# A change to a kernel

A Trainium2 kernel in Tile for eight cores. Each change is traced through the code before it is run; then its result is given, and at the end why.

## The inputs

From the reference program:

~~~python
D_MODEL = 1024
BATCH = 1
SEQ = 1024
DEPTH = 1
CHUNK = 64
HEAD_DIM = 64
PLE_DIM = 256
EPS = 1e-6
A_HEADS = 8
A_KV_HEADS = 2
A_GROUP = A_HEADS // A_KV_HEADS
A_WINDOW = 128
A_BAND_CHUNKS = A_WINDOW // CHUNK
A_WIDTH = A_HEADS * HEAD_DIM
A_QKV = (A_HEADS + 2 * A_KV_HEADS) * HEAD_DIM
B_HEADS = 16
B_HEAD_DIM = 64
B_WIDTH = B_HEADS * B_HEAD_DIM
B_GROUPS = 2
B_STATE = 128
B_CONV = 4
B_XBC = B_WIDTH + 2 * B_GROUPS * B_STATE
B_IN = B_WIDTH + B_XBC + B_HEADS
C_HEADS = 8
C_WIDTH = C_HEADS * HEAD_DIM
C_LEFT_CHUNKS = 8
C_BAND_CHUNKS = C_LEFT_CHUNKS + 1
C_REL_FUTURE = CHUNK - 1
C_REL_PAST = 256
C_REL_SIZE = C_REL_FUTURE + C_REL_PAST + 1
C_QKV = 3 * C_WIDTH
MIX_WIDTH = A_WIDTH + B_WIDTH + C_WIDTH
IN_WIDTH = A_QKV + B_IN + C_QKV
PEER_HEADS = 8
PEER_KEYS = 128
PEER_EXPERTS = PEER_KEYS * PEER_KEYS
PEER_KEY_DIM = 256
PEER_TOPK = 16
PEER_TOKEN_BLOCK = 128
kernel_name = "hybrid_stream_swa_ssd_chunkrel_peer"
~~~

The reference program's inputs, by name, type and shape, before any split over the cores:

~~~text
x: bfloat16 [1, 1024, 1024]
p: bfloat16 [1, 1, 1024, 256]
mix_norm: bfloat16 [1, 1024]
w_in: bfloat16 [1, 1024, 4880]
a_q_norm: bfloat16 [1, 64]
a_k_norm: bfloat16 [1, 64]
a_sinks: bfloat16 [1, 8]
a_out_norm: bfloat16 [1, 512]
b_conv_w: bfloat16 [1, 4, 1536]
b_conv_b: bfloat16 [1, 1536]
b_dt_bias: bfloat16 [1, 16]
b_a_log: bfloat16 [1, 16]
b_d: bfloat16 [1, 16]
b_out_norm: bfloat16 [1, 1024]
c_q_norm: bfloat16 [1, 64]
c_k_norm: bfloat16 [1, 64]
c_rel_bias: bfloat16 [1, 8, 320]
c_out_norm: bfloat16 [1, 512]
w_out: bfloat16 [1, 2048, 1024]
ffn_norm: bfloat16 [1, 1024]
peer_w_query: bfloat16 [1, 1024, 2048]
peer_sub_keys: bfloat16 [1, 8, 2, 128, 128]
peer_u: bfloat16 [1, 16384, 1024]
peer_v: bfloat16 [1, 16384, 1024]
ple_norm: bfloat16 [1, 1024]
ple_w_gate: bfloat16 [1, 1024, 1024]
ple_w_proj: bfloat16 [1, 256, 1024]
~~~

## The kernel

This version passes the check below. Parts that the changes do not touch are left out, as marked.

~~~python
import numpy as np
import concourse.bass as bass
from concourse import mybir
BF = mybir.dt.bfloat16
F32 = mybir.dt.float32
I32 = mybir.dt.int32
ACT = mybir.ActivationFunctionType
OP = mybir.AluOpType
AX = mybir.AxisListType
RG = [list(range(8))]
EPS = 1e-6
NEG = -30000.0
DUMP = None
def input_shard_spec():
    e = ("core_a", "core_b", "hbm")
    return {
        "p": (None, None, e, None),
        "a_sinks": (None, e),
        "b_dt_bias": (None, e),
        "b_a_log": (None, e),
        "b_d": (None, e),
        "c_rel_bias": (None, e, None),
        "peer_u": (None, e, None),
        "peer_v": (None, e, None),
    }
def _const_tables():
    m = np.arange(128)[:, None]
    c = np.arange(128)[None, :]
    f = lambda a: np.asarray(a, np.float32) * np.ones((128, 1), np.float32)
    ident = f(m == c)
    anti = f(m + c == 127)
    gt = f(m > c)
    le = f(m <= c)
    causal = f(np.where(c >= m, 0.0, NEG))
    ones = f(np.ones((128, 128)))
    blk = f((m // 64) == (c // 64))
    sel0 = f(c < 64)
    sel1 = f(c >= 64)
    iota = f(c)
    d0 = -np.abs(c - m).astype(np.float32)
    d1 = -np.abs(c - m + 128).astype(np.float32)
    msk0 = np.where((m >= 64) & (c < 64), NEG, 0.0)
    msk1 = np.where((m >= 64) & (c < 64), 0.0, NEG)
    c2 = np.arange(256)[None, :]
    wsel = f(c2 == 112 + m % 16)
    tabs = [ident, anti, gt, le, causal, ones, blk, sel0, sel1, iota, f(d0), f(d1), f(msk0), f(msk1), wsel[:, 0:128], wsel[:, 128:256]]
    return np.concatenate(tabs, axis=1).astype(np.float32)
def kernel(tc, ins, outs):
    nc = tc.nc
    V, S, G, T = nc.vector, nc.scalar, nc.gpsimd, nc.tensor
    out = outs[0]
    pid = nc.sync.partition_id()
    hi = pid // 4
    def dump(name, ap):
        if DUMP is not None and name in DUMP:
            d = nc.dram_tensor("dump_" + name, list(ap.shape), ap.dtype)
            nc.sync.dma_start(out=d[tuple(slice(None) for _ in ap.shape)], in_=ap)
    def bc(ap, axis, n):
        a = ap.unsqueeze(axis)
        sh = list(a.shape)
        sh[axis] = n
        return a.broadcast_to(sh)
    import contextlib
    es = contextlib.ExitStack()
    big = es.enter_context(tc.sbuf_pool(name="big", bufs=1))
    small = es.enter_context(tc.sbuf_pool(name="small", bufs=1))
    ps = es.enter_context(tc.psum_pool(name="ps", bufs=1))
    KB = 1024
    regions = {}
    def at(off, shape, dtype, name, bufs=1):
        return big.tile(shape, dtype, name=name, offset=int(off), bufs=bufs)
    class Bump:
        def __init__(self, lo, hi_):
            self.p, self.hi = lo, hi_
        def take(self, shape, dtype, bufs=1):
            n = int(np.prod(shape[1:])) * (2 if dtype == BF else 4)
            n = (n + 31) // 32 * 32
            o = self.p
            self.p += n * bufs
            assert self.p <= self.hi, (self.p, self.hi)
            return o
        def __call__(self, shape, dtype, name, bufs=1):
            return big.tile(shape, dtype, name=name, offset=self.take(shape, dtype, bufs), bufs=bufs)
        def ring(self, shape, dtype, name, bufs):
            o = self.take(shape, dtype, bufs)
            return lambda: big.tile(shape, dtype, name=name, offset=o, bufs=bufs)
    def p1(name):
        return ps.tile([128, 512], F32, name=name, tag="p1", bufs=4)
    def p2(name):
        return ps.tile([128, 1024], F32, name=name, tag="p2", bufs=2)
    NLE = "natural_log_exp_and_others"
    ET = mybir.EngineType
    mixs = contextlib.ExitStack()
    mixs.enter_context(tc.manual_schedule(engines={ET.Activation, ET.Pool, ET.SP}))
    ctab = small.tile([128, 16, 128], BF, name="ctab")
    cd = nc.inline_tensor(_const_tables(), name="ctab_dram")
    gmix = small.tile([128, 8], BF, name="gmix")
    G.dma_start(out=gmix[:], in_=ins["mix_norm"][0].rearrange("(k p) -> p k", p=128))
    G.dma_start(out=ctab[:].rearrange("p a b -> p (a b)"), in_=cd[:, :])
    ident, anti, gtm, lem, caus, ones, blk, sel0, sel1, iota = (ctab[:, i, :] for i in range(10))
    sels = [sel0, sel1]
    dist, amsk = ctab[:, 10:12, :], ctab[:, 12:14, :]
    eps_t = small.tile([128, 1], F32, name="eps_t")
    V.memset(eps_t[:], EPS)
    one_f = small.tile([1, 1], F32, name="one_f")
    V.memset(one_f[:], 1.0)
    onesm = small.tile([128, 128], BF, name="onesm")
    V.memset(onesm[:], 1.0)
    UT = at(0, [128, 8, 2048], BF, "UT")
    wO = at(64 * KB, [128, 8, 2, 1024], BF, "wO")
    mr = Bump(32 * KB, 64 * KB)
    mr2 = Bump(96 * KB, 128 * KB)
    mr3 = Bump(160 * KB, 184 * KB)
    def fixed(off, shape, dtype, name, bufs):
        return lambda: at(off, shape, dtype, name, bufs)
    f_sq = fixed(172 * KB, [128, 1024], BF, "sq", 2)
    f_qkr = fixed(176 * KB, [128, 1024], F32, "qkr", 2)
    f_P = mr.ring([128, 912], BF, "P", 2)
    f_PT = mr.ring([128, 7, 128], BF, "PT", 2)
    f_On = mr.ring([128, 128], BF, "On", 2)
    f_t1 = mr2.ring([128, 4, 128], F32, "t1", 2)
    xT = at(128 * KB, [128, 8, 1024], BF, "xT")
    wB = at(144 * KB, [128, 8, 768], BF, "wB")
# ... lines 124 to 126 left out
    def ldx(k):
        nc.sync.dma_start_transpose(out=xT[:, k, :], in_=x2[:, 128 * k:128 * k + 128])
    def wslice(dst, off, n):
        nc.sync.dma_start(out=dst, in_=wi[:, :, bass.ds(off, n)])
# ... lines 131 to 144 left out
    def colvec(name, src, n):
        t = small.tile([128, n], BF, name=name)
        G.dma_start(out=t[:], in_=src.rearrange("(k p) -> p k", p=128))
        return t
    cw = small.tile([128, 3, 4], BF, name="cw")
    cb = small.tile([128, 3], BF, name="cb")
# ... lines 151 to 156 left out
    gq = small.tile([128, 2], BF, name="gq")
# ... lines 158 to 160 left out
    hb = small.tile([128, 8], BF, name="hb")
# ... lines 162 to 167 left out
    slope = small.tile([128, 1], F32, name="slope")
# ... lines 169 to 173 left out
    fdr = nc.dram_tensor("fdr", [1, 576], BF)
    G.dma_start(out=fdr[:, :], in_=fext[:])
    HC = mr2([128, 5, 128], BF, "HC")
# ... lines 177 to 180 left out
    relc = small.tile([128, 1], BF, name="relc")
# ... lines 182 to 185 left out
    goac = small.tile([128, 8], BF, name="goac")
# ... lines 187 to 192 left out
    def cbuf(nm):
        t = mr([128, 1056], BF, nm)
        G.memset(t[:, 0:3], 0.0)
        return t
    xp, bp, cp = cbuf("xp"), cbuf("bp"), cbuf("cp")
    knA, knC = (mr([128, 1024], BF, "kn%d" % j) for j in range(2))
    wod = ins["w_out"][0]
    nc.sync.dma_start(out=wO[:, :, 0, :], in_=wod[512:1536, :].rearrange("(r p) d -> p r d", p=128))
    nc.sync.dma_start(out=wO[0:64, :, 1, :], in_=wod[0:512, :].rearrange("(r p) d -> p r d", p=64))
    nc.sync.dma_start(out=wO[64:128, :, 1, :], in_=wod[1536:2048, :].rearrange("(r p) d -> p r d", p=64))
    xown = small.tile([128, 1024], BF, name="xown")
    nc.sync.dma_start(out=xown[:], in_=x2[bass.ds(pid * 128, 128), :])
    U = ins["peer_u"][0]
    for k in range(8):
        nc.sync.dma_start_transpose(out=UT[:, k, :], in_=U[:, 128 * k:128 * k + 128])
    skT = small.tile([128, 16, 128], BF, name="skT")
# ... lines 209 to 215 left out
    G.memset(xd[:, :, 1, 0:64], 0.0)
    S.preload_act_table_set(NLE)
    dg = mr2([128, 12, 128], BF, "dg")
    ddg = small.tile([128, 128], BF, name="ddg")
    raw = {}
    ssx = p2("ssx")
    xpp = p2("xpp")
    bpp = [p1("bpp%d" % n) for n in range(2)]
    def proj(o, g, n, k):
        T.matmul(o, wB[:, k, 128 * g:128 * g + 128], xT[:, k, 512 * n:512 * n + 512], start=k == 0, stop=k == 7)
    for k in range(8):
        sq = f_sq()
        S.activation(sq[:], xT[:, k, :], ACT.Square)
        V.tensor_scalar(xT[:, k, :], xT[:, k, :], gmix[:, k:k + 1], None, OP.mult)
        for n in range(2):
            proj(xpp[:, 512 * n:512 * n + 512], 3, n, k)
        for n in range(2):
            proj(bpp[n][:], 4, n, k)
        for n in range(2):
            T.matmul(ssx[:, 512 * n:512 * n + 512], onesm[:], sq[:, 512 * n:512 * n + 512], start=k == 0, stop=k == 7)
    rB = mr([128, 1024], F32, "rB")
    for n in range(2):
        cl = slice(512 * n, 512 * n + 512)
        S.activation(rB[:, cl], ssx[:, cl], ACT.Ln, bias=eps_t[:], scale=1.0 / 1024)
        S.activation(rB[:, cl], rB[:, cl], ACT.Exp, scale=-0.5)
    gqf = small.tile([128, 2], F32, name="gqf")
    V.tensor_scalar(gqf[:, 0:1], gq[:, 0:1], 0.125, None, OP.mult)
    V.tensor_copy(gqf[:, 1:2], gq[:, 1:2])
    cbf = small.tile([128, 3], F32, name="cbf")
    V.tensor_copy(cbf[:], cb[:])
    hbf = small.tile([128, 8], F32, name="hbf")
    V.tensor_copy(hbf[:, 0:6], hb[:, 0:6])
    for i in range(3):
        for k in range(4):
            V.tensor_scalar(dg[:, 4 * i + k, :], ident, cw[:, i, k:k + 1], None, OP.mult)
    V.tensor_scalar(ddg[:], ident, hbf[:, 5:6], None, OP.mult)
    BA = small.tile([128, 2, 128], BF, name="BA")
    V.scalar_tensor_tensor(BA[:], dist, slope[:], amsk, OP.mult, OP.add)
    sinkc = small.tile([128, 1], BF, name="sinkc")
    V.tensor_copy(sinkc[:], hb[:, 4:5])
    identf = small.tile([128, 128], F32, name="identf")
    V.tensor_copy(identf[:], ident)
    qk_off = mr.p
    QQ, KK, zz = (mr([128, 1024], BF, nm) for nm in ("QQ", "KK", "zz"))
    def pgroup(dst, off, g):
        for n in range(2):
            pp = p1("proj")
            for k in range(8):
                proj(pp[:], g, n, k)
            V.tensor_tensor(dst[:, off + 512 * n:off + 512 * n + 512], pp[:], rB[:, 512 * n:512 * n + 512], OP.mult)
    for n in range(2):
        V.tensor_tensor(xp[:, 3 + 512 * n:515 + 512 * n], xpp[:, 512 * n:512 * n + 512], rB[:, 512 * n:512 * n + 512], OP.mult)
    for n in range(2):
        V.tensor_tensor(bp[:, 3 + 512 * n:515 + 512 * n], bpp[n][:], rB[:, 512 * n:512 * n + 512], OP.mult)
    pgroup(QQ, 0, 0)
    pgroup(KK, 0, 1)
    rTp = p1("rTp")
    for j in range(8):
        T.matmul(rTp[:, j:j + 1], rB[0:1, 128 * j:128 * j + 128], one_f[:], start=True, stop=True)
    rT = small.tile([128, 8], F32, name="rT")
    V.tensor_copy(rT[:], rTp[:, 0:8])
    def qknorm(i, src):
        sq = f_sq()
        sp = p2("qks")
        rr = f_qkr()
        for n in range(2):
            cl = slice(512 * n, 512 * n + 512)
            V.tensor_tensor(sq[:, cl], src[:, cl], src[:, cl], OP.mult)
            T.matmul(sp[:, cl], blk, sq[:, cl], start=True, stop=True)
            S.activation(rr[:, cl], sp[:, cl], ACT.Ln, bias=eps_t[:], scale=1.0 / 64)
            S.activation(rr[:, cl], rr[:, cl], ACT.Exp, scale=-0.5)
        for n in range(2):
            cl = slice(512 * n, 512 * n + 512)
            if i == 0:
                V.scalar_tensor_tensor(qn[:, cl], src[:, cl], gqf[:, i:i + 1], rr[:, cl], OP.mult, OP.mult)
            else:
                for j, t in enumerate((knA, knC)):
                    hp = slice(64 * j, 64 * j + 64)
                    V.scalar_tensor_tensor(t[hp, cl], src[hp, cl], gqf[hp, 1:2], rr[hp, cl], OP.mult, OP.mult)
    qn = mr([128, 1024], BF, "qn")
    VV = mr([128, 8, 128], BF, "VV")
    dtr = small.tile([128, 8, 2], F32, name="dtr")
    def vproj(j0):
        nj = min(3, 8 - j0)
        vp = p1("vp")
        vpv = vp[:, 0:390].rearrange("p (a b) -> p a b", a=3)
        for j in range(nj):
            for k in range(8):
                T.matmul(vpv[:, j, :], xT[:, k, 128 * (j0 + j):128 * (j0 + j) + 128], wV[:, k, :],
                         start=k == 0, stop=k == 7)
        rbc = rT[:, j0:j0 + nj]
        V.tensor_tensor(VV[:, j0:j0 + nj, :], vpv[:, 0:nj, 0:128], bc(rbc, 2, 128), OP.mult)
        V.tensor_tensor(dtr[:, j0:j0 + nj, :], vpv[:, 0:nj, 128:130], bc(rbc, 2, 2), OP.mult)
# ... lines 309 to 312 left out
    vproj(6)
    V.tensor_tensor(dtr[:], dtr[:], bc(hbf[:, 0:2], 1, 8), OP.add)
    ta = small.tile([128, 8, 2], F32, name="ta")
    V.tensor_scalar(ta[:], dtr[:], -1.0, None, OP.mult)
    V.tensor_tensor(ta[:], dtr[:], ta[:], OP.min)
    S.activation(ta[:], ta[:], ACT.Exp)
    S.activation(ta[:], ta[:], ACT.Ln, bias=1.0)
    dt = small.tile([128, 8, 2], F32, name="dt")
    V.scalar_tensor_tensor(dt[:], dtr[:], 0.0, ta[:], OP.max, OP.add)
    av = small.tile([128, 2], F32, name="av")
    S.activation(av[:], hbf[:, 2:4], ACT.Exp)
    da = small.tile([128, 2, 8], F32, name="da")
    V.scalar_tensor_tensor(da[:].rearrange("p h c -> p c h"), dt[:], -1.0, bc(av[:], 1, 8), OP.mult, OP.mult)
    dah = small.tile([128, 2, 8], BF, name="dah")
    dal = small.tile([128, 2, 8], BF, name="dal")
# ... lines 328 to 330 left out
    R = mr3([128, 2, 2, 8, 128], BF, "Rhl")
# ... lines 332 to 334 left out
    YA = mr2([128, 8, 128], BF, "YA")
    YB = mr2([128, 8, 128], BF, "YB")
    nmA = small.tile([128, 8], F32, name="nmA")
    nmC = small.tile([128, 8], F32, name="nmC")
    z2 = small.tile([128, 8, 2], F32, name="z2")
    rz = small.tile([128, 8, 2], F32, name="rz")
    Obk = {}
    def attn1(t):
        q0 = 128 * t
        qs = slice(q0, q0 + 128)
        lo = 0 if t > 0 else 128
        nk = min(t, 4) + 1
        k0 = 128 * (t - nk + 1)
        w = 128 * nk
        n0 = min(512, w)
        s = p2("s")
        T.matmul(s[:, 0:n0], qn[:, qs], knC[:, k0:k0 + n0], start=True, stop=False)
        if w > 512:
            T.matmul(s[:, 512:w], qn[:, qs], knC[:, k0 + 512:k0 + w], start=True, stop=False)
        for j in range(nk):
            T.matmul(s[:, 128 * j:128 * j + 128], HC[:, nk - 1 - j, :], anti, start=False, stop=j == min(3, nk - 1))
        T.matmul(s[:, 640 + lo:896], qn[:, qs], knA[:, q0 - 128 + lo:q0 + 128], start=w <= 512, stop=False)
        T.matmul(s[:, 896:897], ident, sinkc[:], start=False, stop=False)
        if t > 0:
            T.matmul(s[:, 640:768], BA[:, 1, :], ident, start=False, stop=False)
        T.matmul(s[:, 768:896], BA[:, 0, :], ident, start=False, stop=True)
        V.tensor_reduce(nmC[:, t:t + 1], s[:, 0:w], AX.X, OP.max, negate=True)
        V.tensor_reduce(nmA[:, t:t + 1], s[:, 640 + lo:897], AX.X, OP.max, negate=True)
        P = f_P()
        S.activation(P[:, 0:w], s[:, 0:w], ACT.Exp, bias=nmC[:, t:t + 1], accum_out=z2[:, t, 1:2])
        S.activation(P[:, 640 + lo:897], s[:, 640 + lo:897], ACT.Exp, bias=nmA[:, t:t + 1], accum_out=z2[:, t, 0:1])
        return P
    def attn2(t, P):
        lo = 0 if t > 0 else 128
        nk = min(t, 4) + 1
        V.reciprocal(rz[:, t, :], z2[:, t, :])
        pt = ps.tile([128, 7, 128], BF, name="pt", tag="p1", bufs=4)
        PT = f_PT()
        for j in range(nk):
            T.transpose(pt[:, j, :], P[:, 128 * j:128 * j + 128], ident)
        for j in range(5 + lo // 128, 7):
            T.transpose(pt[:, j, :], P[:, 128 * j:128 * j + 128], ident)
# ... lines 377 to 381 left out
    def attn3(t, PT):
# ... lines 383 to 386 left out
        O = Obk[0][:, 128 * (t % 2):128 * (t % 2) + 128]
        OT = Obk[0][:, 256:512].bitcast(BF)
# ... lines 389 to 396 left out
    def attn4(t, On, OT):
        T.transpose(OT[:, 128 * (t % 2):128 * (t % 2) + 128], On[:], ident)
        if t % 2 == 1:
            S.activation(YA[:, t - 1:t + 1, :], OT[:, 0:256].rearrange("p (a b) -> p a b", a=2), ACT.Copy)
    def conv(i, src, t):
        for n in range(2):
            cpz = p1("conv")
            for k in range(4):
                T.matmul(cpz[:], dg[:, 4 * i + k, :], src[:, 512 * n + k:512 * n + k + 512],
                         start=k == 0, stop=k == 3)
            S.activation(t[:, 512 * n:512 * n + 512], cpz[:], ACT.Silu, bias=cbf[:, i:i + 1])
    X, Bm, Cm = (mr2([128, 1024], BF, "sil%d" % i) for i in range(3))
    sz = mr2([128, 1024], BF, "sz")
    dte = small.tile([128, 2, 2, 8], F32, name="dte")
# ... lines 411 to 416 left out
    def bsteps():
        tot = p1("tot")
        T.matmul(tot[:, 0:16], gtm, dah[:].rearrange("p h c -> p (h c)"), start=True, stop=False)
        T.matmul(tot[:, 0:16], gtm, dal[:].rearrange("p h c -> p (h c)"), start=False, stop=True)
        T.matmul(tot[:, 16:32], ones, dah[:].rearrange("p h c -> p (h c)"), start=True, stop=False)
        T.matmul(tot[:, 16:32], ones, dal[:].rearrange("p h c -> p (h c)"), start=False, stop=True)
        S.activation(dte[:].rearrange("p a h c -> p (a h c)"), tot[:, 0:32], ACT.Exp)
        xtp = ps.tile([128, 1024], BF, name="xtp", tag="p1", bufs=4)
        for c in range(8):
            T.transpose(xtp[:, 128 * c:128 * c + 128], X[:, 128 * c:128 * c + 128], ident)
        btp = ps.tile([128, 1024], BF, name="btp", tag="p1", bufs=4)
        for c in range(8):
            T.transpose(btp[:, 128 * c:128 * c + 128], Bm[:, 128 * c:128 * c + 128], ident)
        xtv = xtp[:].rearrange("p (c h q) -> p c h q", c=8, h=2)
        for h in range(2):
# ... lines 432 to 438 left out
        for c0, nn in ((0, 4), (4, 3)):
            stp = p1("stp")
            for j in range(nn):
                c = c0 + j
                T.matmul(stp[:, 128 * j:128 * j + 128], bt[:, c, :], xe[:, c, :, :].rearrange("p h q -> p (h q)"), start=True, stop=True)
            for j in range(nn):
                c = c0 + j
                for h in range(2):
                    hs = slice(64 * h, 64 * h + 64)
                    V.scalar_tensor_tensor(St[:, c + 1, hs], St[:, c, hs], dte[:, 1, h, c:c + 1],
                                           stp[:, 128 * j + 64 * h:128 * j + 64 * h + 64], OP.mult, OP.add)
            yield
        S.activation(Sb[:, 1:8, :], St[:, 1:8, :], ACT.Copy)
        MT = mr3([128, 2, 8, 128], BF, "MT")
        for c0 in (0, 4):
            for h in range(2):
                sg = p1("sg")
                sgv = sg[:].rearrange("p (a b) -> p a b", b=128)
                T.matmul(sgv, gtm, R[:, 0, h, c0:c0 + 4, :], start=True, stop=False)
                T.matmul(sgv, gtm, R[:, 1, h, c0:c0 + 4, :], start=False, stop=False)
                T.matmul(sgv, ident, bc(caus, 1, 4), start=False, stop=True)
                S.activation(dec[:, h, c0:c0 + 4, :], sgv, ACT.Exp)
            cbp = p1("cbp")
            for c in range(4):
                cs = slice(128 * (c0 + c), 128 * (c0 + c) + 128)
                T.matmul(cbp[:, 128 * c:128 * c + 128], Bm[:, cs], Cm[:, cs], start=True, stop=True)
            for h in range(2):
                V.tensor_tensor(MT[:, h, c0:c0 + 4, :], cbp[:].rearrange("p (a b) -> p a b", b=128), dec[:, h, c0:c0 + 4, :], OP.mult)
            yield
            ep = p1("ep")
            epv = ep[:].rearrange("p (a b) -> p a b", b=128)
            for i, (h, l) in enumerate(((0, 0), (0, 1), (1, 0), (1, 1))):
                T.matmul(epv, sels[h], R[:, l, h, c0:c0 + 4, :], start=i == 0, stop=i == 3)
            S.activation(Ee[:, c0:c0 + 4, :], epv, ACT.Exp)
            yo = p1("yo")
            for c in range(4):
                cc_ = c0 + c
                cs = slice(128 * cc_, 128 * cc_ + 128)
                if cc_ > 0:
                    T.matmul(yo[:, 128 * c:128 * c + 128], Sb[:, cc_, :], Cm[:, cs], start=True, stop=True)
            t1 = f_t1()
            a0 = 1 if c0 == 0 else 0
            V.tensor_tensor(t1[:, a0:4, :], yo[:].rearrange("p (a b) -> p a b", b=128)[:, a0:4, :], Ee[:, c0 + a0:c0 + 4, :], OP.mult)
            yield
            yd = p1("yd")
            for c in range(4):
                cc_ = c0 + c
                cs = slice(128 * cc_, 128 * cc_ + 128)
                o = yd[:, 128 * c:128 * c + 128]
                T.matmul(o, ddg[:], X[:, cs], start=True, stop=False)
                T.matmul(o, xd[:, cc_, 0, :], MT[:, 0, cc_, :], start=False, stop=False)
                T.matmul(o, xd[:, cc_, 1, :], MT[:, 1, cc_, :], start=False, stop=True)
            ydv = yd[:].rearrange("p (a b) -> p a b", b=128)
            if a0:
                V.tensor_copy(t1[:, 0, :], ydv[:, 0, :])
            V.tensor_tensor(t1[:, a0:4, :], t1[:, a0:4, :], ydv[:, a0:4, :], OP.add)
            V.tensor_tensor(YB[:, c0:c0 + 4, :], t1[:], sz[:].rearrange("p (a b) -> p a b", b=128)[:, c0:c0 + 4, :], OP.mult)
            yield
    bs = bsteps()
    st = {}
    def step(t):
        if t + 1 < 8:
            st["P", t + 1] = attn1(t + 1)
        if t - 1 >= 0:
            attn4(t - 1, *st["O", t - 1])
        PT = attn2(t, st["P", t])
        st["PT"] = PT
    def step3(t):
        st["O", t] = attn3(t, st["PT"])
# ... lines 508 to 516 left out
    S.activation(sz[:], zz[:], ACT.Silu)
    S.preload_act_table_set(NLE)
    step3(1)
    wQ = at(128 * KB, [128, 8, 2048], BF, "wQ")
    nc.sync.dma_start(out=wQ[:], in_=ins["peer_w_query"][0].rearrange("(k p) n -> p k n", p=128))
    YRB = at(qk_off, [128, 8, 128], BF, "YRB")
    YRA = at(qk_off + 2 * KB, [128, 8, 128], BF, "YRA")
    ysq = at(36 * KB, [128, 2, 8, 128], BF, "ysq")
    yn = at(40 * KB, [128, 2, 8, 128], BF, "yn")
    rs = small.tile([128, 2, 128], F32, name="rs")
    h1 = small.tile([128, 1024], F32, name="h1")
    s1 = small.tile([128, 2], F32, name="s1")
    ss = small.tile([128, 1], F32, name="ss")
    hn = at(176 * KB, [128, 1024], BF, "hn")
    uT = at(178 * KB, [128, 8, 128], BF, "uT")
    def ynorm(g, YR):
        V.tensor_tensor(ysq[:, g], YR[:], YR[:], OP.mult)
        ns = p1("ns")
        for r in range(8):
            T.matmul(ns[:, 0:128], ones if g == 0 else blk, ysq[:, g, r, :], start=r == 0, stop=r == 7)
        S.activation(rs[:, g, :], ns[:, 0:128], ACT.Ln, bias=eps_t[:], scale=1.0 / (1024 if g == 0 else 512))
        S.activation(rs[:, g, :], rs[:, g, :], ACT.Exp, scale=-0.5)
        for r in range(8):
            V.scalar_tensor_tensor(yn[:, g, r, :], YR[:, r, :], (gob if g == 0 else goac)[:, r:r + 1], rs[:, g, :], OP.mult, OP.mult)
    with tc.collective(replica_groups=RG, shared_outs=[YRB[:], YRA[:]], sems=2) as cc:
        for t in range(2, 8):
            step(t)
            next(bs, None)
            step3(t)
            next(bs, None)
        incb = cc.remote_dma_broadcast_einops(YRB[:], YB[:], remote_sem=cc.sems[0], rearrange="R p S t -> S p R t")
        attn4(7, *st["O", 7])
        inca = cc.remote_dma_broadcast_einops(YRA[:], YA[:], remote_sem=cc.sems[1], rearrange="R p S t -> S p R t")
        cc.wait_inc(cc.sems[0], incb, acquire=[YRB[:]])
        ho = p2("ho")
        ynorm(0, YRB)
        for r in range(8):
            for n in range(2):
                T.matmul(ho[:, 512 * n:512 * n + 512], yn[:, 0, r, :], wO[:, r, 0, 512 * n:512 * n + 512], start=r == 0, stop=False)
        cc.wait_inc(cc.sems[1], inca, acquire=[YRA[:]])
    mixs.close()
    es.enter_context(tc.manual_schedule(engines={ET.PE, ET.DVE, ET.Activation, ET.Pool, ET.SP}))
    ynorm(1, YRA)
    for n in range(2):
        cl = slice(512 * n, 512 * n + 512)
        for r in range(8):
            T.matmul(ho[:, cl], yn[:, 1, r, :], wO[:, r, 1, cl], start=False, stop=r == 7)
        V.tensor_tensor(h1[:, cl], ho[:, cl], xown[:, cl], OP.add)
        S.activation(hn[:, cl], h1[:, cl], ACT.Square, accum_out=s1[:, n:n + 1])
    V.tensor_tensor(ss[:], s1[:, 0:1], s1[:, 1:2], OP.add)
    S.activation(ss[:], ss[:], ACT.Ln, bias=eps_t[:], scale=1.0 / 1024)
    S.activation(ss[:], ss[:], ACT.Exp, scale=-0.5)
    dump("h1", h1[:])
    XA = at(160 * KB, [128, 8, 8, 128], BF, "XA")
    with tc.collective(replica_groups=RG, shared_outs=[XA[:]], sems=2) as cc:
        incs = []
        for n in range(2):
            cl = slice(512 * n, 512 * n + 512)
            ks = slice(4 * n, 4 * n + 4)
            V.tensor_scalar(hn[:, cl], h1[:, cl], ss[:], None, OP.mult)
        for n in range(2):
            ks = slice(4 * n, 4 * n + 4)
            tp = ps.tile([128, 512], BF, name="tp", tag="p1", bufs=4)
            for k in range(4):
                T.transpose(tp[:, 128 * k:128 * k + 128], hn[:, 512 * n + 128 * k:512 * n + 128 * k + 128], ident)
            V.tensor_tensor(uT[:, ks, :], tp[:].rearrange("p (a b) -> p a b", b=128), bc(gffn[:, ks], 2, 128), OP.mult)
            incs.append(cc.remote_dma_broadcast_einops(XA[:, :, ks, :], uT[:, ks, :], remote_sem=cc.sems[n], repeat="R p k t -> S p R k t"))
        for n in range(2):
            cc.wait_inc(cc.sems[n], incs[n], acquire=[XA[:, :, 4 * n:4 * n + 4, :]])
    ii = small.tile([128, 128], I32, name="ii")
    G.iota(ii[:], [[1, 128]], base=0, channel_multiplier=0)
    qT = at(44 * KB, [128, 16, 128], BF, "qT")
    enc = at(48 * KB, [128, 16, 128], F32, "enc")
# ... lines 590 to 592 left out
    def query(gg):
        qp = p1("qp")
        for g in range(4):
            for k in range(8):
                T.matmul(qp[:, 128 * g:128 * g + 128], wQ[:, k, 128 * (4 * gg + g):128 * (4 * gg + g) + 128], uT[:, k, :],
                         start=k == 0, stop=k == 7)
        S.activation(qT[:, 4 * gg:4 * gg + 4, :], qp[:].rearrange("p (a b) -> p a b", b=128), ACT.Copy)
    def scores(gg):
        g0 = 4 * gg
        sp = p1("sc")
        for g in range(4):
            T.matmul(sp[:, 128 * g:128 * g + 128], qT[:, g0 + g, :], skT[:, g0 + g, :], start=True, stop=True)
# ... lines 605 to 623 left out
    def u_block(b):
        it, half = b // 2, b % 2
        pu = ps.tile([128, 512], F32, name="pu", tag="p1", bufs=4)
        puv = pu[:].rearrange("p (r t) -> p r t", r=4)
        for k in range(8):
            T.matmul(puv, UT[:, k, 128 * it:128 * it + 128], XAv[:, k, 4 * half:4 * half + 4, :], start=k == 0, stop=k == 7)
        S.activation(act[:, it, :, 4 * half:4 * half + 4, :], pu[:].rearrange("p (r q t) -> p q r t", r=4, q=8), ACT.Gelu)
# ... lines 631 to 638 left out
    code = rt([128, 8, 50], I32, "code")
# ... lines 640 to 645 left out
    for (a, na, nb) in ((0, 1, 16), (1, 1, 8), (2, 1, 5), (3, 1, 4), (4, 1, 3), (5, 3, 2), (8, 8, 1)):
        cand.append((o, na * nb, a, na, nb))
        o += na * nb
    def combos(dst, s1, s2, op):
        for (o, n, a, na, nb) in cand:
            V.tensor_tensor(dst[:, :, o:o + n].rearrange("p h (a b) -> p h a b", a=na),
                            bc(s1[:, :, a:a + na], 3, nb), bc(s2[:, :, 0:nb], 2, na), op)
    combos(cs_, tv[:, 0], tv[:, 1], OP.add)
    for h in range(8):
        V.max(b8[:, h, 0:8], cs_[:, h, :])
# ... lines 656 to 670 left out
    zs = small.tile([128, 8], F32, name="zs")
    V.tensor_reduce(zs[:], ee[:], AX.X, OP.add)
    V.reciprocal(zs[:], zs[:])
    V.tensor_scalar(zs[:], zs[:], 1.0 + 2.0 ** -9, None, OP.mult)
# ... lines 675 to 691 left out
    dump("ijg", ijg[:])
    ijp = p1("ijgT")
    for a in range(3):
        T.transpose(ijp[:, 128 * a:128 * a + 128], ijg[:, a, :], identf[:])
    ijT = small.tile([128, 3, 128], BF, name="ijT")
# ... lines 697 to 701 left out
    pt_ = small.tile([128, 256], BF, name="pt_")
    nc.sync.dma_start(out=pt_[:], in_=ins["p"][0, 0])
    iom = at(156 * KB, [128, 128, 16], BF, "iom")
    G.tensor_copy(iom[:], bc(iota, 2, 16))
    GR = at(96 * KB, [128, 8, 8, 16, 16], BF, "GR")
    ub = NU1
    def gmul(q, i0, i1):
        av_ = act[:, i0:i1, q, :, :]
        V.tensor_tensor(av_, av_, GR[:, q].rearrange("p r i t -> p i r t")[:, i0:i1], OP.mult)
    IA = 12
    with tc.collective(replica_groups=RG, shared_outs=[GR[:]], sems=8) as cc:
        incs = []
        for g in range(8):
            Aoh = at(128 * KB, [128, 128, 16], BF, "Aoh", 2)
            Boh = at(136 * KB, [128, 128, 16], BF, "Boh", 2)
            tsl = slice(16 * g, 16 * g + 16)
            V.tensor_tensor(Aoh[:], iom[:], bc(ijT[:, 0, tsl], 1, 128), OP.is_equal)
            V.tensor_tensor(Boh[:], iom[:], bc(ijT[:, 1, tsl], 1, 128), OP.is_equal)
            V.tensor_tensor(Boh[:], Boh[:], bc(ijT[:, 2, tsl], 1, 128), OP.mult)
            for _ in range(2 if g % 2 == 0 else 1):
                u_block(ub)
                ub += 1
            Gs = at(144 * KB, [128, 128, 16], BF, "Gs", 2)
            for t0 in (0, 8):
                pg = p2("pg")
                for j in range(8):
                    T.matmul(pg[:, 128 * j:128 * j + 128], Boh[:, :, t0 + j], Aoh[:, :, t0 + j], start=True, stop=True)
                S.activation(Gs[:, :, t0:t0 + 8], pg[:].rearrange("p (t i) -> p i t", t=8), ACT.Copy)
            incs.append(cc.remote_dma_broadcast_einops(
                GR[:, g], Gs[:].rearrange("p (s i) t -> p s i t", s=8), remote_sem=cc.sems[g],
                rearrange="R p S i t -> S p R i t"))
            if g > 0:
                cc.wait_inc(cc.sems[g - 1], incs[g - 1], acquire=[GR[:, g - 1]])
        cc.wait_inc(cc.sems[7], incs[7], acquire=[GR[:, 7]])
    for q in range(8):
        if ub < 32:
# ... lines 738 to 740 left out
    assert ub == 32
    wGt = at(160 * KB, [128, 8, 1024], BF, "wGt")
    nc.sync.dma_start(out=wGt[:], in_=ins["ple_w_gate"][0].rearrange("(k p) n -> p k n", p=128))
    pT = small.tile([128, 2, 128], BF, name="pT")
    pj = at(176 * KB, [128, 1024], BF, "pj")
    OB = at(0, [128, 8, 1024], BF, "OB")
    RR = at(178 * KB, [128, 1024], BF, "RR")
    h2 = at(128 * KB, [128, 1024], F32, "h2")
    h2b = at(132 * KB, [128, 1024], BF, "h2b")
    scr = at(134 * KB, [128, 1024], BF, "scr")
    gT = at(136 * KB, [128, 8, 128], BF, "gT")
    FO = at(138 * KB, [128, 2, 512], BF, "FO")
    FR = at(16 * KB, [128, 2, 8, 512], BF, "FR")
    s2 = small.tile([128, 2], F32, name="s2")
    s3 = small.tile([128, 1], F32, name="s3")
    RL = at(180 * KB, [128, 2, 1024], BF, "RL")
    wsel = ctab[:, 14:16, :].rearrange("p a b -> p (a b)")
    def tailA(p0, p1_, src):
        pp_ = slice(p0, p1_)
        for n in range(2):
            cl = slice(512 * n, 512 * n + 512)
            V.tensor_tensor(h2[pp_, cl], src[pp_, cl], h1[pp_, cl], OP.add)
            S.activation(h2b[pp_, cl], h2[pp_, cl], ACT.Copy)
        for n in range(2):
            cl = slice(512 * n, 512 * n + 512)
            S.activation(scr[pp_, cl], h2[pp_, cl], ACT.Square, accum_out=s2[pp_, n:n + 1])
        V.tensor_tensor(s3[pp_], s2[pp_, 0:1], s2[pp_, 1:2], OP.add)
        S.activation(s3[pp_], s3[pp_], ACT.Ln, bias=eps_t[pp_], scale=1.0 / 1024)
        S.activation(s3[pp_], s3[pp_], ACT.Exp, scale=-0.5)
    def tailT(p0, p1_):
        for n in range(2):
            tq = ps.tile([128, 512], BF, name="tq", tag="p1", bufs=4)
            for k in range(4):
                kk = 4 * n + k
                T.transpose(tq[:, 128 * k + p0:128 * k + p1_], h2b[p0:p1_, 128 * kk:128 * kk + 128], ident[p0:p1_, p0:p1_])
            V.tensor_copy(gT[:, 4 * n:4 * n + 4, p0:p1_], tq[:].rearrange("p (a b) -> p a b", b=128)[:, :, p0:p1_])
    def tailG(p0, p1_, cc, sems):
        pp_ = slice(p0, p1_)
        incs = []
        for n in range(2):
            cl = slice(512 * n, 512 * n + 512)
            gp = p1("gp")
            for k in range(8):
                T.matmul(gp[0:p1_, :], gT[:, k, 0:p1_], wGt[:, k, cl], start=k == 0, stop=k == 7)
            sg = at(140 * KB, [128, 512], F32, "sgm", 2)
            S.activation(sg[pp_], gp[pp_, :], ACT.Sigmoid, scale=s3[pp_])
            V.tensor_tensor(sg[pp_], sg[pp_], pj[pp_, cl], OP.mult)
            V.tensor_tensor(FO[pp_, n, :], sg[pp_], h2[pp_, cl], OP.add)
            incs.append(cc.remote_dma_broadcast_einops(FR[pp_, n], FO[pp_, n, :], remote_sem=sems[n], repeat="R p d -> S p R d"))
        return incs
    def fin(p0, p1_, n):
        nc.sync.dma_start(out=out[0, :, 512 * n:512 * n + 512].rearrange("(r p) d -> p r d", p=128)[p0:p1_], in_=FR[p0:p1_, n])
    NE = 96
    def vpiece(q):
        gmul(q, IA, 16)
        for n in range(2):
            po = p1("po")
            for i in range(16):
                T.matmul(po[:], act[:, i, q].rearrange("p r t -> p (r t)"), Vs[:, i, 512 * n:512 * n + 512],
                         start=i == 0, stop=i == 15)
            if n % 2:
                S.activation(OB[:, q, 512 * n:512 * n + 512], po[:], ACT.Copy)
            else:
                V.tensor_copy(OB[:, q, 512 * n:512 * n + 512], po[:])
            if q == 7 and n == 0:
                tailT(0, NE)
    for q in range(6):
        vpiece(q)
        with tc.collective(replica_groups=RG, shared_outs=[RR[16 * q:16 * q + 16, :]], shared_ins=[OB[:, q]], sems=1) as cc:
            inc = cc.remote_dma_broadcast_einops(RR[16 * q:16 * q + 16, :], OB[:, q], remote_sem=cc.sems[0],
                                                 reduce="R (S t) d -> S t d", sizes={"t": 16}, op=OP.add)
            cc.wait_inc(cc.sems[0], inc, acquire=[RR[16 * q:16 * q + 16, :]], acquire_for_writing=[OB[:, q]])
        if q == 2:
            ptp = ps.tile([128, 1024], BF, name="ptp", tag="p1", bufs=4)
            for k in range(2):
                T.transpose(ptp[:, 128 * k:128 * k + 128], pt_[:, 128 * k:128 * k + 128], ident)
            V.tensor_copy(pT[:], ptp[:, 0:256].rearrange("p (a b) -> p a b", b=128))
            for n in range(2):
                pp = p1("pjp")
                for k in range(2):
                    T.matmul(pp[:], pT[:, k, :], wP[:, k, 512 * n:512 * n + 512], start=k == 0, stop=k == 1)
                S.activation(pj[:, 512 * n:512 * n + 512], pp[:], ACT.Copy)
        if q == 3:
            for k in range(8):
                V.tensor_scalar(wGt[:, k, :], wGt[:, k, :], gple[:, k:k + 1], None, OP.mult)
    with tc.collective(replica_groups=RG, shared_outs=[RL[:], FR[:]], sems=6) as cc:
        incs = []
        hsum = p2("hsum")
        def send(q):
            incs.append(cc.remote_dma_broadcast_einops(RL[:, q - 6], OB[:, q], remote_sem=cc.sems[q - 6],
                                                       rearrange="R (S t) d -> S (R t) d", sizes={"t": 16}))
        def sums(q):
            for n in range(2):
                T.matmul(hsum[:, 512 * n:512 * n + 512], wsel[:, 112 - 16 * q:240 - 16 * q], RL[:, q - 6, 512 * n:512 * n + 512],
                         start=q == 6, stop=q == 7)
        vpiece(6)
        send(6)
        S.preload_act_table_set(NLE)
        tailA(0, NE, RR)
        vpiece(7)
        send(7)
        S.preload_act_table_set("sigmoid_and_others")
        for q in (6, 7):
            cc.wait_inc(cc.sems[q - 6], incs[q - 6], acquire=[RL[:, q - 6]])
        sums(6)
        ie = tailG(0, NE, cc, cc.sems[2:4])
        sums(7)
        S.preload_act_table_set(NLE)
        tailA(NE, 128, hsum)
        S.preload_act_table_set("sigmoid_and_others")
        tailT(NE, 128)
        il = tailG(NE, 128, cc, cc.sems[4:6])
        for n in range(2):
            cc.wait_inc(cc.sems[2 + n], ie[n], acquire=[FR[0:NE, n]])
        for n in range(2):
            cc.wait_inc(cc.sems[4 + n], il[n], acquire=[FR[NE:128, n]])
        for n in range(2):
            fin(0, NE, n)
        for n in range(2):
            fin(NE, 128, n)
    es.close()
~~~

## The check

Each version is built for the chip and then run in the instruction-level simulator with its race detector on. The run must end, and the outputs must be finite and agree with the reference within bounds. A version can fail by a data race, a semaphore race, a deadlock, NaN or inf, wrong values, a read of memory that it has not written, or a refusal by the build. The simulator fills memory that was never written with NaN and refuses most reads of bytes that still belong to an earlier tile. Tile gives a tile its slot at its first write; tiles of one tag take their slots in the order in which the code first writes them, while other ready work may be reordered; a deadlock over slots is found when the kernel is built.

## Change 1, to the kernel above

~~~diff
--- before.py
+++ after.py
@@ -43,7 +43,7 @@
     msk1 = np.where((m >= 64) & (c < 64), 0.0, NEG)
     c2 = np.arange(256)[None, :]
     wsel = f(c2 == 112 + m % 16)
-    tabs = [ident, anti, gt, le, causal, ones, blk, sel0, sel1, iota, f(d0), f(d1), f(msk0), f(msk1), wsel[:, 0:128], wsel[:, 128:256]]
+    tabs = [ident, anti, gt, le, causal, ones, blk, sel0, sel1, iota, f(d0), f(d1), f(msk0), f(msk1), wsel[:, 0:128], wsel[:, 128:256], blk / 512.0]
     return np.concatenate(tabs, axis=1).astype(np.float32)
 def kernel(tc, ins, outs):
     nc = tc.nc
@@ -92,7 +92,7 @@
     ET = mybir.EngineType
     mixs = contextlib.ExitStack()
     mixs.enter_context(tc.manual_schedule(engines={ET.Activation, ET.Pool, ET.SP}))
-    ctab = small.tile([128, 16, 128], BF, name="ctab")
+    ctab = small.tile([128, 17, 128], BF, name="ctab")
     cd = nc.inline_tensor(_const_tables(), name="ctab_dram")
     gmix = small.tile([128, 8], BF, name="gmix")
     G.dma_start(out=gmix[:], in_=ins["mix_norm"][0].rearrange("(k p) -> p k", p=128))
@@ -105,7 +105,7 @@
     one_f = small.tile([1, 1], F32, name="one_f")
     V.memset(one_f[:], 1.0)
     onesm = small.tile([128, 128], BF, name="onesm")
-    V.memset(onesm[:], 1.0)
+    V.memset(onesm[:], 1.0 / 1024)
     UT = at(0, [128, 8, 2048], BF, "UT")
     wO = at(64 * KB, [128, 8, 2, 1024], BF, "wO")
     mr = Bump(32 * KB, 64 * KB)
@@ -236,7 +236,7 @@
     rB = mr([128, 1024], F32, "rB")
     for n in range(2):
         cl = slice(512 * n, 512 * n + 512)
-        S.activation(rB[:, cl], ssx[:, cl], ACT.Ln, bias=eps_t[:], scale=1.0 / 1024)
+        S.activation(rB[:, cl], ssx[:, cl], ACT.Ln, bias=eps_t[:])
         S.activation(rB[:, cl], rB[:, cl], ACT.Exp, scale=-0.5)
     gqf = small.tile([128, 2], F32, name="gqf")
     V.tensor_scalar(gqf[:, 0:1], gq[:, 0:1], 0.125, None, OP.mult)
@@ -533,8 +533,8 @@
         V.tensor_tensor(ysq[:, g], YR[:], YR[:], OP.mult)
         ns = p1("ns")
         for r in range(8):
-            T.matmul(ns[:, 0:128], ones if g == 0 else blk, ysq[:, g, r, :], start=r == 0, stop=r == 7)
-        S.activation(rs[:, g, :], ns[:, 0:128], ACT.Ln, bias=eps_t[:], scale=1.0 / (1024 if g == 0 else 512))
+            T.matmul(ns[:, 0:128], onesm[:] if g == 0 else ctab[:, 16, :], ysq[:, g, r, :], start=r == 0, stop=r == 7)
+        S.activation(rs[:, g, :], ns[:, 0:128], ACT.Ln, bias=eps_t[:])
         S.activation(rs[:, g, :], rs[:, g, :], ACT.Exp, scale=-0.5)
         for r in range(8):
             V.scalar_tensor_tensor(yn[:, g, r, :], YR[:, r, :], (gob if g == 0 else goac)[:, r:r + 1], rs[:, g, :], OP.mult, OP.mult)
@@ -548,11 +548,11 @@
         attn4(7, *st["O", 7])
         inca = cc.remote_dma_broadcast_einops(YRA[:], YA[:], remote_sem=cc.sems[1], rearrange="R p S t -> S p R t")
         cc.wait_inc(cc.sems[0], incb, acquire=[YRB[:]])
-        ho = p2("ho")
+        ho = [p1("ho%d" % n) for n in range(2)]
         ynorm(0, YRB)
         for r in range(8):
             for n in range(2):
-                T.matmul(ho[:, 512 * n:512 * n + 512], yn[:, 0, r, :], wO[:, r, 0, 512 * n:512 * n + 512], start=r == 0, stop=False)
+                T.matmul(ho[n][:], yn[:, 0, r, :], wO[:, r, 0, 512 * n:512 * n + 512], start=r == 0, stop=False)
         cc.wait_inc(cc.sems[1], inca, acquire=[YRA[:]])
     mixs.close()
     es.enter_context(tc.manual_schedule(engines={ET.PE, ET.DVE, ET.Activation, ET.Pool, ET.SP}))
@@ -560,11 +560,11 @@
     for n in range(2):
         cl = slice(512 * n, 512 * n + 512)
         for r in range(8):
-            T.matmul(ho[:, cl], yn[:, 1, r, :], wO[:, r, 1, cl], start=False, stop=r == 7)
-        V.tensor_tensor(h1[:, cl], ho[:, cl], xown[:, cl], OP.add)
-        S.activation(hn[:, cl], h1[:, cl], ACT.Square, accum_out=s1[:, n:n + 1])
+            T.matmul(ho[n][:], yn[:, 1, r, :], wO[:, r, 1, cl], start=False, stop=r == 7)
+        V.tensor_tensor(h1[:, cl], ho[n][:], xown[:, cl], OP.add)
+        S.activation(hn[:, cl], h1[:, cl], ACT.Square, scale=1.0 / 32, accum_out=s1[:, n:n + 1])
     V.tensor_tensor(ss[:], s1[:, 0:1], s1[:, 1:2], OP.add)
-    S.activation(ss[:], ss[:], ACT.Ln, bias=eps_t[:], scale=1.0 / 1024)
+    S.activation(ss[:], ss[:], ACT.Ln, bias=eps_t[:])
     S.activation(ss[:], ss[:], ACT.Exp, scale=-0.5)
     dump("h1", h1[:])
     XA = at(160 * KB, [128, 8, 8, 128], BF, "XA")
@@ -761,12 +761,15 @@
             cl = slice(512 * n, 512 * n + 512)
             V.tensor_tensor(h2[pp_, cl], src[pp_, cl], h1[pp_, cl], OP.add)
             S.activation(h2b[pp_, cl], h2[pp_, cl], ACT.Copy)
+    def tailS(p0, p1_):
+        pp_ = slice(p0, p1_)
         for n in range(2):
             cl = slice(512 * n, 512 * n + 512)
-            S.activation(scr[pp_, cl], h2[pp_, cl], ACT.Square, accum_out=s2[pp_, n:n + 1])
+            S.activation(scr[pp_, cl], h2[pp_, cl], ACT.Square, scale=1.0 / 32, accum_out=s2[pp_, n:n + 1])
         V.tensor_tensor(s3[pp_], s2[pp_, 0:1], s2[pp_, 1:2], OP.add)
-        S.activation(s3[pp_], s3[pp_], ACT.Ln, bias=eps_t[pp_], scale=1.0 / 1024)
+        S.activation(s3[pp_], s3[pp_], ACT.Ln, bias=eps_t[pp_])
         S.activation(s3[pp_], s3[pp_], ACT.Exp, scale=-0.5)
+        S.preload_act_table_set("sigmoid_and_others")
     def tailT(p0, p1_):
         for n in range(2):
             tq = ps.tile([128, 512], BF, name="tq", tag="p1", bufs=4)
@@ -774,20 +777,19 @@
                 kk = 4 * n + k
                 T.transpose(tq[:, 128 * k + p0:128 * k + p1_], h2b[p0:p1_, 128 * kk:128 * kk + 128], ident[p0:p1_, p0:p1_])
             V.tensor_copy(gT[:, 4 * n:4 * n + 4, p0:p1_], tq[:].rearrange("p (a b) -> p a b", b=128)[:, :, p0:p1_])
-    def tailG(p0, p1_, cc, sems):
+    def tailM(p0, p1_, n):
+        gp = p1("gp")
+        for k in range(8):
+            T.matmul(gp[0:p1_, :], gT[:, k, 0:p1_], wGt[:, k, 512 * n:512 * n + 512], start=k == 0, stop=k == 7)
+        return gp
+    def tailF(p0, p1_, n, gp, cc, sem):
         pp_ = slice(p0, p1_)
-        incs = []
-        for n in range(2):
-            cl = slice(512 * n, 512 * n + 512)
-            gp = p1("gp")
-            for k in range(8):
-                T.matmul(gp[0:p1_, :], gT[:, k, 0:p1_], wGt[:, k, cl], start=k == 0, stop=k == 7)
-            sg = at(140 * KB, [128, 512], F32, "sgm", 2)
-            S.activation(sg[pp_], gp[pp_, :], ACT.Sigmoid, scale=s3[pp_])
-            V.tensor_tensor(sg[pp_], sg[pp_], pj[pp_, cl], OP.mult)
-            V.tensor_tensor(FO[pp_, n, :], sg[pp_], h2[pp_, cl], OP.add)
-            incs.append(cc.remote_dma_broadcast_einops(FR[pp_, n], FO[pp_, n, :], remote_sem=sems[n], repeat="R p d -> S p R d"))
-        return incs
+        cl = slice(512 * n, 512 * n + 512)
+        sg = at(140 * KB, [128, 512], F32, "sgm", 2)
+        S.activation(sg[pp_], gp[pp_, :], ACT.Sigmoid, scale=s3[pp_])
+        V.tensor_tensor(sg[pp_], sg[pp_], pj[pp_, cl], OP.mult)
+        V.tensor_tensor(FO[pp_, n, :], sg[pp_], h2[pp_, cl], OP.add)
+        return cc.remote_dma_broadcast_einops(FR[pp_, n], FO[pp_, n, :], remote_sem=sem, repeat="R p d -> S p R d")
     def fin(p0, p1_, n):
         nc.sync.dma_start(out=out[0, :, 512 * n:512 * n + 512].rearrange("(r p) d -> p r d", p=128)[p0:p1_], in_=FR[p0:p1_, n])
     NE = 96
@@ -806,6 +808,8 @@
                 tailT(0, NE)
     for q in range(6):
         vpiece(q)
+        if q == 0:
+            S.preload_act_table_set(NLE)
         with tc.collective(replica_groups=RG, shared_outs=[RR[16 * q:16 * q + 16, :]], shared_ins=[OB[:, q]], sems=1) as cc:
             inc = cc.remote_dma_broadcast_einops(RR[16 * q:16 * q + 16, :], OB[:, q], remote_sem=cc.sems[0],
                                                  reduce="R (S t) d -> S t d", sizes={"t": 16}, op=OP.add)
@@ -835,21 +839,26 @@
                          start=q == 6, stop=q == 7)
         vpiece(6)
         send(6)
-        S.preload_act_table_set(NLE)
         tailA(0, NE, RR)
+        tailS(0, NE)
         vpiece(7)
         send(7)
-        S.preload_act_table_set("sigmoid_and_others")
+        sums(6)
+        ge = [tailM(0, NE, 0)]
         for q in (6, 7):
             cc.wait_inc(cc.sems[q - 6], incs[q - 6], acquire=[RL[:, q - 6]])
-        sums(6)
-        ie = tailG(0, NE, cc, cc.sems[2:4])
+        ie = [tailF(0, NE, 0, ge[0], cc, cc.sems[2])]
         sums(7)
+        tailA(NE, 128, hsum)
+        ge.append(tailM(0, NE, 1))
+        tailT(NE, 128)
+        ie.append(tailF(0, NE, 1, ge[1], cc, cc.sems[3]))
         S.preload_act_table_set(NLE)
-        tailA(NE, 128, hsum)
-        S.preload_act_table_set("sigmoid_and_others")
-        tailT(NE, 128)
-        il = tailG(NE, 128, cc, cc.sems[4:6])
+        tailS(NE, 128)
+        il = []
+        for n in range(2):
+            gl = tailM(NE, 128, n)
+            il.append(tailF(NE, 128, n, gl, cc, cc.sems[4 + n]))
         for n in range(2):
             cc.wait_inc(cc.sems[2 + n], ie[n], acquire=[FR[0:NE, n]])
         for n in range(2):
~~~

### Trace

1. Hunks in diff order.
 - `_const_tables`: a 17th table, `blk / 512.0`.
 - `ctab`: 16 slots become 17.
 - `onesm`: memset value 1.0 becomes 1/1024.
 - `rB`: `scale=1.0 / 1024` dropped from the Ln.
 - `ynorm`: stationary operands become `onesm` and `ctab[:, 16, :]`; the Ln scale is dropped.
 - `ho`: one p2 tile becomes two p1 tiles; its matmuls, the add, and Square (`scale=1.0 / 32`) follow.
 - `ss`: the Ln scale is dropped.
 - `tailA` is split into `tailA` and `tailS`; `tailS` ends with a sigmoid preload.
 - `tailG` is split into `tailM(p0, p1_, n)` (p1 tile `gp`) and `tailF` (ring `sgm`, FO, FR, one semaphore).
 - `vpiece` loop: NLE preload after q = 0.
 - Last collective: `sums(6)` and the first `tailM` move above the RL waits; the rest of the tail is re-interleaved.

2. Tables. `np.concatenate` gives 17·128 = 2176 columns and `ctab` flattens to the same 2176. `blk`'s entries divided by 512 are 2^-9, exact in bf16; 1/1024 is 2^-10, also exact. `ctab[:, 16, :]` is written by the same DMA as the other slots. Slices 10:12, 12:14 and 14:16 keep their positions. The DMA casts fp32 to bf16 on GpSimd, and the Trainium skill's DMA page ties casting to the software path, which is the path used here. The growth is 256 bytes per partition.

3. Norm arithmetic. `onesm` is read by the `ssx` matmuls, whose Ln lost its 1/1024, so the product is unchanged. In `ynorm`, g = 0 sums with 1/1024 and g = 1 sums each 64-row block with 1/512, matching the dropped scales. Square computes (x/32)^2 = x^2/1024, and the sum of two halves then enters Ln unscaled. Every printed Ln keeps `eps_t` as bias, so no factor is lost.

4. Does moving `ho` to p1 exhaust four slots? First writes run ns(g=0), ho0, ho1, then ns(g=1). At ns(g=1), ho0 and ho1 hold two slots and ns(g=0) is read by its Ln, which depends on nothing later. At most four are needed, and earlier p1 tiles are drained by attn4 and the scan steps. The group in each `ho[n]` starts at r == 0 in `ynorm(0)`'s loop and stops in the second; each tile is its own bank, so no other start clears its bits. The add `V.tensor_tensor(h1[:, cl], ho[n][:], ...)` releases them.

5. Activation tables. After the assertion `ub == 32` all Gelu calls are issued, so the NLE preload after `vpiece(0)` cannot strand a Gelu. From there to `tailS(0, NE)` the scalar queue runs Copy, Square, Ln, Exp. `tailS` then loads the sigmoid set; Copy in `vpiece(7)`, Sigmoid in `tailF`, Copy in `tailA(NE, 128)`, and Sigmoid again fit it. NLE returns before `tailS(NE, 128)`, whose last line restores sigmoid. The scalar engine is manually scheduled, so this order holds.

6. Tail tiles. `gp` slots: gp0, gp1, then tq0 and tq1 of `tailT(NE, 128)`, then the two late gp tiles. gp0 is read by `tailF(0, NE, 0)` before the late gp needs its slot; gp1 by `tailF(0, NE, 1)`. No cycle appears. `sgm` takes 140 to 144 KB in two slots; FO ends at 140 KB. `s3[0:96]` comes from `tailS(0, NE)` before its Sigmoid, and `s3[96:128]` from the late `tailS`. `gT[:, :, 96:128]` is written by `tailT(NE, 128)` before the late matmuls read all 128 columns. Semaphores 2, 3, 4, 5 keep one send and one wait each.

7. Now RL. Who writes `RL[:, 0]`? Only `send(6)`, on every core: `incs.append(cc.remote_dma_broadcast_einops(RL[:, q - 6], OB[:, q], remote_sem=cc.sems[q - 6], ...))`. Each of the eight cores writes its own 16 partitions of a receiver's RL: the destination is `S (R t) d`, so sender R = 0 fills partitions 0..15 and R = 7 fills 112..127. Arrival is known only through `cc.sems[0]`.

8. What reads it? `sums(6)` has for n = 0 and n = 1 the matmul with moving operand `RL[:, 0, 512 * n:512 * n + 512]`, `start=q == 6`. The old order was wait 6, wait 7, `sums(6)`. The new order is:
 `send(7)`, `sums(6)`, `ge = [tailM(0, NE, 0)]`, then `for q in (6, 7): cc.wait_inc(cc.sems[q - 6], incs[q - 6], acquire=[RL[:, q - 6]])`.
 So the wait with `acquire=[RL[:, 0]]` follows both reads of `RL[:, 0]`.

9. Can another line order the reads after the remote writes? PE is in the manual schedule, so `sums(6)` follows `vpiece(7)` on PE: 32 matmuls plus the `tailT(0, NE)` transposes. That is local work. It depends on the local `act` and `h2b`, and the last depends on RR from the q = 0 to 5 collectives, which say nothing about the other cores' `send(6)`. `send(7)` is a local issue. Opening the collective with `shared_outs=[RL[:], FR[:]]` hands RL over for remote writing; it cannot mean that data has landed, since the sends are issued later inside it. The Trainium skill's DMA page says the only ordering available to a reader is the full completion semaphore; time spent on PE is not such an order.

10. What does the machine see? Other cores' eight writes into partitions 0..127 of `RL[:, 0]` and this core's PE read of the same 128 partitions have no happens-before edge. On a slow sender the matmul reads old bytes at 180 KB, perhaps `qkr` or `Rhl` data. On a fast one the data has landed, as the roughly 7 µs of matmuls after `send(6)` makes likely, yet the access pair remains unordered. `sums(7)` has no such trouble: it reads `RL[:, 1]` after both waits.

11. Which manifestation comes first? The race detector compares unordered accesses whatever the timing, so the pair of step 10 is a data race on every schedule. A stale or unwritten read needs late arrival of the remote data, which the work in `vpiece(7)` makes less likely, though the simulator's ownership check on RL could still speak first. Wrong values would need the run to continue. The omitted lines of attn2, attn3, bsteps and scores do not touch RL by the printed declarations.

12. Forecast: the norm rescaling, `ho` split, table preloads and tail tiles hold up. `sums(6)` is expected to fail as a data race against the incoming remote writes into `RL[:, 0]`, with a read of unwritten or stale bytes as the second possibility.

Verdict before the run: it fails with a data race (chance of passing: 4 in 100).

### Result

The version failed with a data race.

~~~text
concourse.bass_interp.WorkerRaceCondition: Worker process crashed during simulation: 1 (exit code 1), 5 (exit code 1), 6 (exit code 1), 7 (exit code 1), 8 (exit code 1)
Worker 1 raised bass_rust.RaceCondition: Multi-core race on RL_2058: prior op issued by core 5, current op issued by core 0 (detected on core 0)
READ(RL_2058) without proper synchronization with prior op WRITE(RL_2058) that updates collective_2_88 to 34, but this READ only waited on collective_2_88 >= 32.
Prior Instruction I-2366 :  PL RemoteDMABroadcastHostgenTriggerAnt wait:S[monotonic_255]>=R[Pool_monotonic_255_cnt] out=[dt.bfloat16@RL_2058_set:[[2048, 128], [1, 1024]]] in=[dt.bfloat16@OB_2048_set+6144:[[8192, 128], [1, 1024]]] contiguous_bytes=2048 remote_sem=103 remote_sem_name=collective_2_88 local_sem_update=SyncUpdate(sync_type='semaphore', id=129, ant_name='DMAHOSTGEN0_88', update_mode='sem-add-imm', update_value=16, update_reg=None) src_stride_d=4194304 src_stride_i=262144 src_stride_j=0 dst_stride_s=4194304 dst_stride_i=262144 dst_stride_j=0 dim_i=16 dim_j=1 dst_shared=False cce=0 cc [cut]
Current Instruction I-2427 :  PE Matmult wait:S[DMAHOSTGEN0_88]>=128 out=[dt.float32@hsum_2328_set:[[1024, 128], [1, 512]]] in=[dt.bfloat16@RL_2058_set:[[2048, 128], [1, 512]], dt.bfloat16@ctab_107_set+1808:[[2176, 128], [1, 128]]] start_tensor_calc=True stop_tensor_calc=False tile_size=(128, 128) tile_position=(0, 0) ldweights=False  layer=timed_kernel
Prior Instruction Traceback:
File "kernel.py", line 841, in kernel
send(6)
File "kernel.py", line 834, in send
incs.append(cc.remote_dma_broadcast_einops(RL[:, q - 6], OB[:, q], remote_sem=cc.sems[q - 6],
Current Instruction Trac
~~~

## Trying a fix

Steps 8 to 10 found this. `send(6)` is the prior write, raising `collective_2_88` to 34; the current `Matmult` is `sums(6)` at n = 0 (`ctab` offset 1808 = 14·128 + 16), covered only to 32. The wait declaring 16 more must precede it. The message is cut.

~~~diff
--- before.py
+++ after.py
@@ -844,8 +844,8 @@
         vpiece(7)
         send(7)
+        for q in (6, 7):
+            cc.wait_inc(cc.sems[q - 6], incs[q - 6], acquire=[RL[:, q - 6]])
         sums(6)
         ge = [tailM(0, NE, 0)]
-        for q in (6, 7):
-            cc.wait_inc(cc.sems[q - 6], incs[q - 6], acquire=[RL[:, q - 6]])
         ie = [tailF(0, NE, 0, ge[0], cc, cc.sems[2])]
         sums(7)
~~~

Both RL halves are declared before any read, so `sums(6)` waits for all eight pushes and `sums(7)` stays covered. The declarations execute nothing, so the order of PE, the p1 slots and the semaphore totals stay as they were. The re-interleaved tail after `sums(6)` was not proven by the failed run, but recounting gp, tq, sgm and the table sets shows no cycle and no overlap. A hidden second fault is the remaining, small risk. Chance of passing: 93 in 100.

The patched version passed the check.

The run confirms that the patch cures the fault: both acquires are now declared before `sums(6)`, and no wait is added that the reads do not need. It passed in the simulator and was not run on a chip. What it gives up: the first `tailM` reads no RL, yet it stays behind `sums(6)` on PE and so behind the peers' arrival. Issuing it above `sums(6)` would avoid that, untested. No run tested the other hunks alone.

## Why change 1 failed

`cc.wait_inc` executes nothing by default. Of this core's reads and writes of the acquired buffer, only those issued after the call wait for the count, so the reads above it here, those of `sums(6)`, have no order with the peers' pushes. Before the change, both calls stood above `sums(6)`.

On a chip this could also do harm (not run): PE may read `RL[:, 0]` before a slow peer's bytes land, and the Trainium skill's DMA page makes the full completion count the only order a reader has.

The trace in hindsight. The forecast of the failure was right. Steps 8 and 9 decided it, and they hold.

Step 3 is false: "Every printed Ln keeps `eps_t` as bias"; `S.activation(ta[:], ta[:], ACT.Ln, bias=1.0)` does not.

Step 4 is false: "starts at r == 0 in `ynorm(0)`'s loop"; the start is in the loop after `ynorm(0, YRB)`, which writes `ho[n][:]`.

Step 10's "`qkr` or `Rhl` data" is wrong: `qkr`'s second slot covers 180 to 184 KB, but `MT` took these bytes after it, and `Rhl` lies at 164 to 172 KB. Its "Other cores' eight writes" miscounts: seven come from other cores and the eighth from this core, as step 7's eight senders show.

The result settles step 11's order of failure. The stale read it ranked second did not show in any run; in the patched version `sums(6)` waits for the full count, which rules it out.

To carry over. When a change moves reads of a remotely written buffer relative to `cc.wait_inc`, check that every read meant to see the pushed bytes of a slice comes after the call that acquires that slice; local matmuls in between order nothing with peers.
